# A change to a kernel

A Trainium2 kernel in raw Bass. Each change is traced through the code before it is run; then its result is given, and at the end why.

## The inputs

From the reference program:

~~~python
D_MODEL = 1024
BATCH = 1
SEQ = 1024
DEPTH = 1
SSD_HEADS = 8
SSD_HEAD_DIM = 64
SSD_INNER = SSD_HEADS * SSD_HEAD_DIM
SSD_GROUPS = 2
SSD_STATE = 128
SSD_CONV = 4
SSD_CHUNK = 128
SSD_XBC = SSD_INNER + 2 * SSD_GROUPS * SSD_STATE
DT_MIN = 0.001
DT_MAX = 0.1
MLA_HEADS = 8
MLA_NOPE = 64
MLA_ROPE = 32
MLA_QK = MLA_NOPE + MLA_ROPE
MLA_V = 64
MLA_Q_RANK = 256
MLA_KV_RANK = 128
MLA_INNER = MLA_HEADS * MLA_V
ROPE_THETA = 10000.0
ATTN_BLOCK = 128
MAX_POS_OFFSET = 4096
D_MIX = SSD_INNER + MLA_INNER
IN_SPLITS = (SSD_INNER, SSD_XBC, SSD_HEADS, MLA_Q_RANK, MLA_KV_RANK, MLA_ROPE)
D_IN_PROJ = sum(IN_SPLITS)
MOE_GROUPS = 4
MOE_EXPERTS_PER_GROUP = 8
MOE_EXPERTS = MOE_GROUPS * MOE_EXPERTS_PER_GROUP
MOE_TOP_K = 2
MOE_FF = 256
N_MOD = 6
EPS = 1e-6
kernel_name = "hymba_ssd_mla_hmoe_block"
~~~

The reference program's inputs, by name, type and shape:

~~~text
x: float32 [1, 1024, 1024]
c: float32 [1, 1024]
positions: int32 [1, 1024]
ada_w: float32 [1, 1024, 6144]
ada_b: float32 [1, 6144]
pre_norm_mix: float32 [1, 1024]
post_norm_mix: float32 [1, 1024]
pre_norm_ffn: float32 [1, 1024]
post_norm_ffn: float32 [1, 1024]
w_in: float32 [1, 1024, 1960]
conv_w: float32 [1, 4, 1024]
conv_b: float32 [1, 1024]
dt_bias: float32 [1, 8]
a_log: float32 [1, 8]
d_skip: float32 [1, 8]
ssd_norm: float32 [1, 512]
q_norm: float32 [1, 256]
w_uq: float32 [1, 256, 8, 96]
kv_norm: float32 [1, 128]
w_ukv: float32 [1, 128, 8, 128]
mla_out_norm: float32 [1, 512]
w_out: float32 [1, 1024, 1024]
w_group_router: float32 [1, 1024, 4]
b_group_router: float32 [1, 4]
w_expert_router: float32 [1, 1024, 32]
b_expert_router: float32 [1, 4, 8]
w_gate: float32 [1, 32, 1024, 256]
w_up: float32 [1, 32, 1024, 256]
w_down: float32 [1, 32, 256, 1024]
~~~

## The kernel

This version passes the check below. Parts that the changes do not touch are left out, as marked.

~~~python
import math
from contextlib import ExitStack
import numpy as np
import concourse.bass as bass
from concourse import mybir
F32 = mybir.dt.float32
BF16 = mybir.dt.bfloat16
I32 = mybir.dt.int32
ALU = mybir.AluOpType
ACT = mybir.ActivationFunctionType
AX_X = mybir.AxisListType.X
P = 128
# ... lines 13 to 18 left out
def hybrid_block(nc, x, c, positions, ada_w, ada_b, pre_norm_mix, post_norm_mix, pre_norm_ffn,
# ... lines 20 to 23 left out
    NT = T // P
    KC = D // P
# ... lines 26 to 41 left out
    NG, EPG = b_expert_router.shape[1:]
    E = NG * EPG
# ... lines 44 to 50 left out
    with ctx:
        def sem(name):
            return ctx.enter_context(nc.semaphore(name))
        at = [(nc.sbuf_base + 31) // 32 * 32]
# ... lines 55 to 59 left out
        ident = keep("ident", [P, P])
# ... lines 61 to 97 left out
        rstd = keep("rstd", [P, 8, NT])
# ... lines 99 to 101 left out
        rb_row = keep("rb_row", [P, NG + E])
# ... lines 103 to 105 left out
        HT = P // 2
        RING = 6
        NTILE = (E + 2 * T // HT) // 2
# ... lines 109 to 113 left out
        free_i = keep("free_i", [P, E], I32)
# ... lines 115 to 117 left out
        def place(name, off, shape, dt=F32):
            return nc.alloc_sbuf_tensor_at(name, shape, dt, offset=REGION + off)
        W_IN_B = KC * w_in.shape[2] * 4
        R_A = 0
# ... lines 122 to 124 left out
        R_U = R_Z + NT * IN_SSD * 4
# ... lines 126 to 178 left out
        SLIM = R_U + 8192
        slim = [place(f"slim{i}", SLIM + 256 * i, [P, NT, H]) for i in range(14)]
        dt_x, dt_abs, dt_e, dt_s, dt_z, dt_r, dt_m, dt_all, adt, acs, tot, dec_in, dec_out, dec_all = slim
        big = lambda name, off: place(name, off, [P, D])
        h2_T = place("h2_T", R_A + 81920, [P, KC, P])
        cat = big("cat", R_A + 86016)
        cat_T = [place(f"cat_T{i}", o, [P, KC, P]) for i, o in enumerate((R_A + 90112, R_S))]
        h2 = [big(f"h2_{i}", R_U + 4096 * i) for i in range(2)]
        x2 = [big(f"x2_{i}", R_S + 4096 * (i + 1)) for i in range(2)]
        y_sc = big("y_sc", R_S + 12288)
        h2_rows = nc.dram_tensor("h2_rows", [T, D], F32).ap()
        y_rows = nc.dram_tensor("y_rows", [2 * T, D], F32).ap()
        x2_rows = nc.dram_tensor("x2_rows", [T, D], F32).ap()
        mod_out = nc.dram_tensor("mod_out", [ada_w.shape[2] // (2 * D) - 1, 2 * D], F32).ap()
# ... lines 193 to 198 stand in the diff
        LANE = HT
        front = lambda name, off, shape: nc.alloc_sbuf_tensor_at(name, shape, F32, offset=FRONT + off)
        logits = front("logits", 0, [P, NT, NG + E])
        both = front("both", 1152, [P, NT, E])
        before = front("before", 2176, [P, NT, E])
        lm, cand = (front(f"lm{i}", 3200 + 128 * i, [P, E]) for i in range(2))
        g_max = front("top0", 3584, [P, NT])
        code = front("code", 3680, [P, 1])
        g_code, g_mask = (front(f"g_code{i}", 3712 + 32 * i, [P, NG]) for i in range(2))
        rev = front("rev", 3776, [P, E])
        rank, high, lane = (front(f"rank{i}", 3904 + 64 * i, [P, 2, NT]) for i in range(3))
        g_ex = front("g_ex", 4096, [P, NT, NG])
# ... lines 211 to 219 left out
        picked = place("picked", R_S + 20480, [P, 2, NT, E])
        prod = place("prod", R_S + 22528, [P, 2, NT, E])
        half_oh = place("half_oh", R_S + 12288, [P, 2, NT, 2 * NTILE])
        late = lambda name, i, shape: place(name, R_S + 4096 + 128 * i, shape)
        n_half, base_t, near32, incl, upto, off_row, off_hit = (late(f"late{i}", i, [P, E])[:, :] for i in range(7))
# ... lines 225 to 233 left out
        assert len(W_OFF) == RING and all(o % 32 == 0 for o in W_OFF) and E * 4 == 128
# ... lines 235 to 255 left out
        PS = ctx.enter_context(nc.psum_tensor("PS", [P, 8, HALF], F32))
        BANK = [PS[:, i, :] for i in range(8)]
# ... lines 258 to 262 left out
        NAMES = """c_loaded small_loaded masks_made x_loaded0 x_loaded1 x_loaded2 x_loaded3 x_loaded4 x_loaded5 x_loaded6 x_loaded7
            win_x_loaded0 win_x_loaded1 win_x_loaded2 win_x_loaded3 win_rest_loaded ada_loaded0 ada_loaded1 hs_dve win_hi_loaded
            first_loaded0 first_loaded1 first_loaded2 first_loaded3 first_loaded4 first_loaded5 first_loaded6 first_loaded7
            first_copied first_turned first_small ada_row_loaded rows_loaded c_ready ada_step acc_ready mod1_ready mod_rows_ready
            mod_summed sq_done rstd_done xn_done xT_done hT_act hT_dve unit_done unit_act unit_dve z_done z_read
            rest_done rest_read conv_done conv_silu consts_T consts_read angle_done trig_done c_sq_done
            w_up_loaded kpe_step kpe_spread cn_done cT_done cT_read rope_step kn_done kn_act kn_dve qn_done qn_act qn_dve
            kpeT_done kpe_act kpe_dve kpe_copied pad_zeroed qpe_done qpeT_done qpe_act qpe_dve v_done v_read
            qk_done max_done exp_done pT_done pT_dve pT_act pv_done inv_done o_copied oT_done o_read dt_pos dt_exp a_exp adt_done cums_done cums_read cums_exp ssd_xT ssd_cb ssd_rows
            ssd_diag ssd_off ssd_state ssd_cbm ssd_arg ssd_xd ssd_xsk ssd_m ssd_y1 ssd_prev ssd_b ssd_exp
            ssd_xds ssd_prevd ssd_y ssd_offr fold_pool fold_pe fold_dve w_out_loaded ssd_ysum y_sq_done cat_done catT_done catT_act catT_dve yo_done
            yo_sq y_out x_res_loaded0 x_res_loaded1 x2_done x2_sq h2_half h2_done h2_stored0 h2_stored1 h2T_done
            h2T_act h2T_dve lg_done lg_read w_r_loaded rt_both w_loaded0 w_loaded1 w_loaded2 w_loaded3 w_loaded4 w_loaded5 pool_step dve_step""".split()
        S = {n: sem(n) for n in NAMES}
        LATE = """tx_done tx_act tx_dve gu_done silu_done hid_done th_done th_read dn_done ye_act ye_dve ye_stored0
# ... lines 278 to 291 stand in the diff
        block_in = nc.Block()
        block = block_in.__enter__()
        ROW0 = 2 * D
        PARTS = ada_w.shape[2] // ROW0
        ada_v = ada_w[0].rearrange("(p k) n -> p k n", k=KC)
        first_v = ada_w[0][:, 0:ROW0].rearrange("(p k) (s q f) -> p k s q f", k=KC, s=2, q=NQ)
        win_v = w_in[0].rearrange("(k p) n -> p k n", p=P)
        XC0, XC1 = IN_SSD, IN_SSD + CH
        col = lambda v: v[0].rearrange("(p k) -> p k", k=v.shape[1] // P)
        rows = lambda v, n=P: v.partition_broadcast(n)
        def ada_place(n):
            return ada_later[n % 2], n % 2, (n - KC) // 2 + 1
# ... lines 304 to 315 left out
        def pe_rows(h):
            return slice(NOPE, QK) if h % 2 == 0 else slice(ROPE, NOPE)
        def nope_rows(h):
            return slice(h % 2 * NOPE, (h % 2 + 1) * NOPE)
# ... lines 320 to 324 left out
        def _(sp):
            def load_ada(n):
                part, k = n // KC, n % KC
# ... lines 328 to 330 left out
                sp.dma_start(buf[:, :], ada_v[:, k, part * ROW0:(part + 1) * ROW0]).then_inc(S[f"ada_loaded{i}"], 16)
            def load_x(t):
                sp.dma_start(x_in[t][:, :], x[0, t * P:(t + 1) * P, :]).then_inc(S[f"x_loaded{t}"], 16)
            def load_first(q, i):
                n, ks = 2 * q + i, slice(i * KC // 2, (i + 1) * KC // 2)
                for s_ in range(2):
                    sp.dma_start(ada_first[n][:, :, s_, :], first_v[:, ks, s_, q, :]).then_inc(S[f"first_loaded{n}"], 16)
            def load_win_x(q):
                ks = slice(q * KQ, (q + 1) * KQ)
# ... lines 340 to 349 left out
            for c0 in range(HALF, CH, CH // 4):
                c1 = c0 + CH // 4
                sp.dma_start(w_x[:, :, c0:c1], win_v[:, :, XC0 + c0:XC0 + c1]).then_inc(S["win_hi_loaded"], 16)
# ... lines 353 to 371 left out
            for part in range(PARTS - 1):
                sp.dma_start(mod_out[part].rearrange("(q n) -> q n", n=HALF), mod4[part][0:P:32, :]).then_inc(S["ada_row_loaded"], 16)
# ... lines 374 to 378 left out
            sp.dma_start(w_r[:, :, 0:NG], w_group_router[0].rearrange("(p k) n -> p k n", k=KC)).then_inc(S["w_r_loaded"], 16)
            sp.dma_start(w_r[:, :, NG:], w_expert_router[0].rearrange("(p k) n -> p k n", k=KC)).then_inc(S["w_r_loaded"], 16)
        pool_steps = [0]
        def inverse_root(pool, q, t, ready, value, n=1, done="rstd_done"):
            pool.wait_ge(ready, value)
            pool_steps[0] += 1
            pool.tensor_scalar(rstd[:, q:q + n, t], stat[:, q:q + n, t], EPS, None, ALU.add).then_inc(S["pool_step"], 1)
            pool.wait_ge(S["pool_step"], pool_steps[0])
            pool.tensor_tensor(rstd[:, q:q + n, t], rstd[:, q:q + n, t], minus_half[:, 0:n], ALU.pow)\
                .then_inc(S[done], 1)
        @block.gpsimd
        def _(pool):
# ... lines 391 to 403 left out
            pool.affine_select(out=ident[:, :], in_=ones[:, :], pattern=[[-1, P]], compare_op=ALU.is_equal,
# ... lines 405 to 417 left out
            for i, (part, v_) in enumerate(((0, post_norm_mix), (1, pre_norm_ffn), (1, post_norm_ffn))):
                for r in range(2):
                    c0 = (i == 2) * 2 + r
                    pool.dma_start(norm4[part][32 * c0:32 * (c0 + 1), :], rows(v_[0, r * HALF:(r + 1) * HALF], 32))\
# ... lines 422 to 455 left out
            pool.wait_ge(S["a_exp"], 1)
            link(pool.tensor_tensor(f(adt), f(dt_all), a_row[:, :].unsqueeze(1).to_broadcast([P, NT, H]), ALU.mult))
            pool.tensor_scalar(f(adt), f(adt), -1.0, None, ALU.mult).then_inc(S["adt_done"], 1)
            pool.wait_ge(S["w_r_loaded"], 32)
            pool.wait_ge(S["ada_row_loaded"], 16 * 4 * (PARTS - 1))
            for i, v in enumerate((B2, A2)):
                link(pool.tensor_tensor(fold[:, :, :], v[:, :].rearrange("p (j k) -> p k j", k=KC), ident[:, :].unsqueeze(1).to_broadcast([P, KC, P]), ALU.mult))
# ... lines 463 to 467 left out
            by_channel = lambda c0: modc[:, c0:c0 + KC].unsqueeze(2).to_broadcast([P, KC, NG + E])
            link(pool.tensor_tensor(fold_r[:, :, :], w_r[:, :, :], by_channel(0), ALU.mult))
# ... lines 470 to 473 left out
            pool.tensor_tensor(w_r[:, :, :], w_r[:, :, :], by_channel(KC), ALU.mult).then_inc(S["fold_pool"], 1)
        @block.scalar
        def _(act):
# ... lines 477 to 486 left out
            def raw_half(t):
                act.wait_ge(S["xT_done"], t + 1)
                act.activation(hT[:, 0:KC // 2, t * P:(t + 1) * P], BANK[t % 2 * 2].rearrange("p (k n) -> p k n", n=P), ACT.Copy)\
# ... lines 490 to 496 left out
            def unit_of(n):
                hh, ct = n // NCT, n % NCT
                act.wait_ge(S["unit_done"], n + 1)
                act.activation(xbc[:, ct, PAD + hh * HALF:PAD + (hh + 1) * HALF], BANK[4 + n % 4][:, :],
                               ACT.Copy).then_inc(S["unit_act"], 1)
# ... lines 502 to 517 left out
            act.dma_start(rb_row[:, 0:NG], rows(b_group_router[0])).then_inc(S["small_loaded"], 16)
            act.dma_start(rb_row[:, NG:], rows(b_expert_router[0].rearrange("g e -> (g e)"))).then_inc(S["small_loaded"], 16)
# ... lines 520 to 532 left out
            def latent_T(t):
                act.wait_ge(S["cT_done"], t + 1)
                cols, b = slice(t * P, (t + 1) * P), latent_bank(t)
                for k in range(QC):
                    act.activation(cT[:, k, cols], BANK[b][:, k * P:(k + 1) * P], ACT.Copy, scale=qn_col[:, k:k + 1])
                act.activation(cT[:, QC, cols], BANK[b][:, QC * P:RKC * P], ACT.Copy,
# ... lines 539 to 555 left out
            for hh in range(NH2):
                half = slice(hh * HALF, (hh + 1) * HALF)
                for p in range(PAIRS):
                    act.wait_ge(S["kn_done"], hh * PAIRS + p + 1)
                    act.activation(kT[2 * p][nope_rows(0), half], BANK[2 + p][nope_rows(0), :], ACT.Copy)\
# ... lines 561 to 563 left out
                for p in range(PAIRS):
# ... lines 565 to 567 left out
                    act.activation(qT[2 * p][nope_rows(0), half], BANK[2 + p][nope_rows(0), :], ACT.Copy, scale=SCALE)\
                        .then_inc(S["qn_act"], 1)
                if hh == 0:
                    for n in range(NH2):
                        act.wait_ge(S["kpeT_done"], n + 1)
                        act.activation(kT[0][pe_rows(0), n * HALF:(n + 1) * HALF], BANK[n][pe_rows(0), :], ACT.Copy)\
                            .then_inc(S["kpe_act"], 1)
                for t in range(hh * NT // 2, (hh + 1) * NT // 2):
                    act.wait_ge(S["v_done"], t + 1)
                    act.activation(v_sb[t][:, :, :], BANK[4 + t % 2].rearrange("p (h d) -> p h d", d=V), ACT.Copy)\
                        .then_inc(S["v_read"], 1)
                act.wait_ge(S["qpeT_done"], hh * NT // 2 + NT // 2)
                for j in (0, 2):
                    for g in range(2):
                        act.activation(qT[4 * g + j][pe_rows(j), half], BANK[6 + g][j * ROPE:(j + 1) * ROPE, :],
                                       ACT.Copy, scale=SCALE).then_inc(S["qpe_act"], 1)
            act.activation(a_row[:, :], a_row[:, :], ACT.Exp).then_inc(S["a_exp"], 1)
            for st in range(UNITS + 1):
# ... lines 586 to 588 left out
                if st < UNITS:
                    p, i, u = unit(st)
                    n, q, b = (i + 1) * P, st // (2 * QUAD), st % 2
                    act.wait_ge(S["max_done"], st + 1)
# ... lines 593 to 596 left out
                    act.activation(probs[b][:, 0:n], PS[:, 2 * b:2 * b + 2, :].rearrange("p a n -> p (a n)")[:, 0:n],
                                   ACT.Exp, bias=row_max[:, b:b + 1],
                                   accum_out=row_sum[:, q % 2, i % QUAD, u:u + 1]).then_inc(S["exp_done"], 1)
                if st >= 1 and unit(st - 1)[1] >= QUAD:
# ... lines 601 to 604 left out
                    act.activation(probsT[g % 4][:, HALF:n], BANK[5][:, 0:n - HALF], ACT.Copy).then_inc(S["pT_act"], 1)
        step_dve = [0]
        @block.vector
        def _(dve):
# ... lines 609 to 615 left out
            def normed(t):
                dve.wait_ge(S["rstd_done"], t + 1)
                dve.tensor_scalar(x_in[t][:, :], x_in[t][:, :], rstd[:, 0, t:t + 1], None, ALU.mult)\
# ... lines 619 to 623 left out
            def ada_chunk(n):
                part, k = n // KC, n % KC
                buf, i, loads = ada_place(n)
                dve.wait_ge(S[f"ada_loaded{i}"], 16 * loads)
                if k == 0:
                    if part > 1:
                        dve.wait_ge(S["mod_summed"], part - 1)
# ... lines 631 to 650 left out
            def first_scaled(q):
# ... lines 652 to 654 left out
                ks = slice(q * KQ, (q + 1) * KQ)
# ... lines 656 to 689 left out
            for o, quarter in ((sin_t, 0.0), (cos_t, 0.25)):
# ... lines 691 to 694 left out
                for part in (turn2, turn3):
                    link(dve.scalar_tensor_tensor(o[:, :, :], turn[:, :, :], -part, o[:, :, :], ALU.mult, ALU.add))
                link(dve.tensor_scalar(o[:, :, :], o[:, :, :], quarter * 2 * math.pi, 3.1415925, ALU.add, ALU.min))
                dve.tensor_scalar(o[:, :, :], o[:, :, :], -3.1415925, None, ALU.max).then_inc(S["angle_done"], 1)
            def add_bias_row(part):
                dve.wait_ge(S["ada_step"], (part + 1) * KC)
                dve.wait_ge(S["ada_row_loaded"], 16 * part)
                dve.tensor_tensor(acc[0:1, :], acc[0:1, :], ada_row[0:1, :], ALU.add).then_inc(S["acc_ready"], 1)
            def mod_rows(part):
                dve.wait_ge(S["rows_loaded"], 16 * 6)
                dve.wait_ge(S["mod_summed"], part)
                lo, hi = slice(0, P // 2), slice(P // 2, P)
                b, o, w = BANK[2], mod4[part - 1], norm4[part - 1]
                if part == 1:
# ... lines 709 to 746 left out
            def latent(t):
                dve.wait_ge(S["rstd_done"], NT + t + 1)
                cols = slice(t * P, (t + 1) * P)
                dve.tensor_scalar(c_n[:, 0:QC, cols], u2[:, t, 0:RQ].rearrange("p (n k) -> p k n", k=QC), rstd[:, 1, t:t + 1], None, ALU.mult)
                dve.tensor_scalar(c_n[:, QC, cols], u2[:, t, RQ:RQ + RKV], rstd[:, 2, t:t + 1], None, ALU.mult)\
# ... lines 752 to 788 left out
            for hh in range(NH2):
                half = slice(hh * HALF, (hh + 1) * HALF)
# ... lines 791 to 812 left out
            for st in range(UNITS + 5):
                if st < UNITS:
                    n, b = (unit(st)[1] + 1) * P, st % 2
                    dve.wait_ge(S["qk_done"], st + 1)
                    dve.tensor_reduce(row_max[:, b:b + 1], PS[:, 2 * b:2 * b + 2, :].rearrange("p a n -> p (a n)")[:, 0:n],
                                      AX_X, ALU.max, negate=True).then_inc(S["max_done"], 1)
# ... lines 819 to 823 left out
                    dve.tensor_copy(probsT[g % 4][:, 0:n], BANK[4][:, 0:n]).then_inc(S["pT_dve"], 1)
# ... lines 825 to 840 left out
        def _(pe):
            pe.wait_ge(S["masks_made"], 1)
            def x_T(t):
# ... lines 844 to 847 left out
                for k in range(KC):
                    last = pe.transpose(BANK[t % 2 * 2 + k // 4][:, k % 4 * P:(k % 4 + 1) * P], x_in[t][:, k * P:(k + 1) * P], ident[:, :])
# ... lines 850 to 861 left out
            def first_turn(q):
                pe.wait_ge(S["first_copied"], q + 1)
                pe.transpose(BANK[1 if q else 5][:, 0:P], mod_rows4[q][:, :], ident[:, :]).then_inc(S["first_turned"], 1)
            def warm(n):
                for _ in range(n):
                    pe.matmul(BANK[6][:, 0:P], ident[:, :], ones[:, :], start=True, stop=True)
# ... lines 868 to 874 left out
            pe.transpose(BANK[7][:, 0:3 * KC], first_rows[:, :], ident[0:3 * KC, 0:3 * KC]).then_inc(S["first_turned"], 1)
# ... lines 876 to 879 left out
            def mod_sum(part):
                pe.wait_ge(S["acc_ready"], part)
                if part == 1:
                    pe.wait_ge(S["hT_act"], NT)
                    pe.wait_ge(S["hT_dve"], NT)
                else:
                    pe.wait_ge(S["mod_rows_ready"], part - 1)
# ... lines 887 to 914 left out
            for n in range(4, NH2 * NCT):
                if n == 4:
# ... lines 917 to 920 left out
                    pe.transpose(BANK[0][:, 0:m], conv_rows[:, :], ident[0:m, 0:m])
                    pe.transpose(BANK[0][:, P:P + NT], pos_f[:, :], ident[0:NT, 0:NT]).then_inc(S["consts_T"], 1)
# ... lines 923 to 929 left out
            def latent_T(t):
# ... lines 931 to 935 left out
                for k in range(RKC):
                    last = pe.transpose(BANK[latent_bank(t)][:, k * P:(k + 1) * P], c_n[:, k, t * P:(t + 1) * P], ident[:, :])
# ... lines 938 to 976 left out
            def turned_query_pe(t):
# ... lines 978 to 981 left out
                for g in range(2):
                    last = pe.transpose(BANK[6 + g][:, t % 4 * P:(t % 4 + 1) * P], q_pe[t % 2][:, g * P:(g + 1) * P], ident[:, :])
                last.then_inc(S["qpeT_done"], 1)
            for hh in range(NH2):
# ... lines 986 to 993 left out
                if hh == 0:
                    pe.wait_ge(S["kpe_spread"], 1)
                    pe.wait_ge(S["cT_read"], NT)
                    for n in range(NH2):
                        for j in range(4):
                            last = pe.transpose(BANK[n][:, j * P:(j + 1) * P],
                                                k_rep[:, n * 4 + j, :, :].rearrange("p a d -> p (a d)"), ident[:, :])
# ... lines 1001 to 1028 left out
            for st in range(UNITS + 5):
                if st < UNITS:
# ... lines 1031 to 1036 left out
                    if st >= 2:
                        pe.wait_ge(S["exp_done"], st - 1)
                    for c0 in range(0, (i + 1) * P, HALF):
                        c1 = min(c0 + HALF, (i + 1) * P)
                        pe.matmul(BANK[2 * b + c0 // HALF][:, 0:c1 - c0], qT[h][0:depth(h), i * P:(i + 1) * P],
                                  kT[h][0:depth(h), c0:c1], start=True, stop=c1 < (i + 1) * P)
                    pe.matmul(BANK[2 * b + i // 4][:, i % 4 * P:(i % 4 + 1) * P], ident_b[:, :], causal_b[:, :],
                              start=False, stop=True).then_inc(S["qk_done"], 1)
# ... lines 1045 to 1059 left out
                if 1 <= st <= UNITS:
                    g, i = st - 1, unit(st - 1)[1]
                    pe.wait_ge(S["exp_done"], g + 1)
# ... lines 1063 to 1066 left out
                    for j in range(i + 1):
                        last = pe.transpose(BANK[4 + j // 4][:, j % 4 * P:(j % 4 + 1) * P],
                                            probs[g % 2][:, j * P:(j + 1) * P], ident[:, :])
                    last.then_inc(S["pT_done"], 1)
                for q in range(GROUPS):
                    if st == last_unit(q) + 4:
                        pe.wait_ge(S["o_copied"], q + 1)
                        for c in range(QUAD):
                            last = pe.transpose(BANK[6 + q % 2][:, c * P:(c + 1) * P], o_sb[q % 2][:, c * P:(c + 1) * P], ident[:, :])
# ... lines 1076 to 1096 left out
        EB = NG
# ... lines 1098 to 1104 left out
        def steps(eng, run):
            eng.wait_ge(S["pairs_made"], 1)
            n_steps = eng.snap(eng.value_load(free_i[0:1, E - 1:E], min_val=1, max_val=NTILE))
# ... lines 1108 to 1117 left out
        with nc.Block() as block:
            @block.sync
            def _(sp):
# ... lines 1121 to 1134 left out
                sp.dma_start(acs_rows.rearrange("c (h l) -> (c h) l", l=P), acs_T[:, :]).then_inc(S["acs_out"], 16)
                sp.wait_ge(S["acs_out"], 16)
# ... lines 1137 to 1168 left out
                sp.wait_ge(S["lg_done"], NT)
                load_down(sp, 5, 5)
                def landed(e):
                    for part in "wud":
                        sp.wait_ge(S[f"{part}_loaded{e % RING}"], 16 * (e // RING + 1))
                        sp.sem_inc(S[f"{part}_ready"], 1)
# ... lines 1175 to 1183 left out
                for e in range(RING, E):
# ... lines 1185 to 1195 left out
                landed(E - 2)
                landed(E - 1)
                used = last_step(E - RING + 2)
# ... lines 1199 to 1204 left out
                more = sp.snap(last_step(E - 1))
# ... lines 1206 to 1214 left out
                for h in range(D // HALF):
                    sp.wait_ge(S["o_done"], NT + h)
                    cols = slice(h * HALF, (h + 1) * HALF)
# ... lines 1218 to 1220 left out
            def _(pool):
# ... lines 1222 to 1257 left out
                pool.wait_ge(S["idx_read"], 1)
                gather(pool, 0)
                gather(pool, 1)
                def scatter(n):
                    b = n % 2
                    if n == 0:
                        pool.wait_ge(S["dst_read"], 1)
# ... lines 1265 to 1284 left out
            def _(pe):
# ... lines 1286 to 1291 left out
                pe.matmul(BANK[5][:, 0:NG + E], ones[:, :], fold_r[:, 0, :], start=True, stop=True).then_inc(S["fold_pe"], 1)
                def busy(bank, n):
                    for _ in range(n):
                        pe.matmul(BANK[bank][:, 0:P], ident[:, :], ones[:, :], start=True, stop=True)
# ... lines 1296 to 1307 left out
                def turned(ch):
                    if ch:
                        pe.wait_ge(S["ssd_prev"], ch)
                    for j in range(NX):
                        last = pe.transpose(BANK[0][:, j * P:(j + 1) * P], chan(j, ch), ident[:, :])
# ... lines 1313 to 1316 left out
                    for g in range(G):
                        pe.transpose(BANK[1][:, g * P:(g + 1) * P], chan(NX + g, ch), ident[:, :])
# ... lines 1319 to 1349 left out
                def cat_T_of(t):
# ... lines 1351 to 1359 left out
                    for k in range(KC):
                        last = pe.transpose(BANK[4 + k // 4][:, k % 4 * P:(k % 4 + 1) * P], cat[:, k::KC], ident[:, :])
# ... lines 1362 to 1376 left out
                        last = pe.matmul(BANK[out_bank(t) + j], cat_T[t % 2][:, k, :],
                                         w_out_sb[:, k, j * HALF:(j + 1) * HALF], start=(k == 0), stop=(k == KC - 1))
                        if m == 2 * KC - 1:
                            last.then_inc(S["yo_done"], 1)
                def h2_T_of(t):
                    pe.wait_ge(S["x2_done"], t + 1)
                    pe.wait_ge(S["catT_act"], min(t + 3, NT))
                    pe.wait_ge(S["catT_dve"], min(t + 3, NT))
                    if t:
                        pe.wait_ge(S["lg_read"], t)
                    for k in range(KC):
                        last = pe.transpose(BANK[4 + k // 4][:, k % 4 * P:(k % 4 + 1) * P], x2[t % 2][:, k::KC], ident[:, :])
# ... lines 1389 to 1394 stand in the diff
                        if k == KC // 2:
                            pe.wait_ge(S["h2T_act"], t + 1)
                        last = pe.matmul(BANK[4][:, 0:NG + E], h2_T[:, k, :], w_r[:, k, :], start=(k == 0), stop=(k == KC - 1))
                    last.then_inc(S["lg_done"], 1)
                for t in range(-3, NT):
                    if t == -2 or t == -1:
                        busy(7, 6)
                    if tile(t + 2):
                        diagonal(t + 2)
                    if t == -1:
                        busy(7, 4)
                    if tile(t + 3):
                        turned(t + 3)
                        decay_rows(t + 3, 0)
                    if t == -2:
                        busy(7, 7)
                    if t == -1:
                        cat_T_of(0)
# ... lines 1413 to 1421 stand in the diff
                        pe.wait_ge(S["cums_read"], 2)
                        busy(7, 5)
                    if tile(t + 3):
                        decay_rows(t + 3, 1)
                    if tile(t + 1):
                        project(t + 1, 4, 8)
# ... lines 1428 to 1436 stand in the diff
                        project(t + 1, 12, 14)
                    if 0 <= t < NT - 2:
                        h2_T_of(t)
                    if tile(t + 1):
                        project(t + 1, 14, 16)
                pe.wait_ge(S["rt_both"], NT - 1)
                pe.matmul(BANK[2][:, 0:(NT - 1) * E], tri_lt[:, :], both[:, 0:NT - 1, :].rearrange("p t e -> p (t e)"), start=True, stop=False)
                pe.matmul(BANK[2][:, 0:(NT - 1) * E], ones[:, :], before[:, 0:NT - 1, :].rearrange("p t e -> p (t e)"), start=False, stop=True)\
                    .then_inc(S["rank_early"], 1)
                pe.wait_ge(S["y_out"], NT - 1)
                for j in range(D // HALF):
                    pe.matmul(BANK[6 + j], ident[:, :], B2[:, j * HALF:(j + 1) * HALF], start=True, stop=False)
                busy(3, 10)
                h2_T_of(NT - 1)
                route(NT - 1)
                pe.wait_ge(S["h2_scaled"], 1)
                for j in range(D // HALF):
                    last = pe.matmul(BANK[6 + j], h2_diag[:, :], y_sc[:, j * HALF:(j + 1) * HALF], start=False, stop=True)
                last.then_inc(S["h2_sum"], 1)
                busy(5, 2)
                for b in (2, 3):
                    pe.matmul(BANK[b][:, 0:E], ones[:, :], before[:, NT - 1, :], start=True, stop=False)
                pe.wait_ge(S["rt_both"], NT)
                pe.matmul(BANK[2][:, 0:E], ones[:, :], both[:, NT - 1, :], start=False, stop=True).then_inc(S["counts_done"], 1)
                pe.matmul(BANK[3][:, 0:E], tri_lt[:, :], both[:, NT - 1, :], start=False, stop=True).then_inc(S["ranks_done"], 1)
                busy(5, 14)
                pe.wait_ge(S["h2_done"], NT)
                for i, (j, t0, t1) in enumerate(SLOT_PARTS):
                    pe.wait_ge(S["slots_done"], i + 1)
                    pe.wait_ge(S["lanes_scaled"], j + 1)
# ... lines 1467 to 1469 left out
                last.then_inc(S["idx_done"], 1)
                busy(5, 24)
                def tokens_T(n, lower):
                    if lower:
                        pe.wait_ge(S[f"xg_loaded{n % 2}"], 16 * (n // 2 + 1))
                    for k in range(KC // 2) if lower else range(KC // 2, KC):
                        last = pe.transpose(BANK[k // 4][:, k % 4 * P:(k % 4 + 1) * P], x_g[n % 2][:, k::KC], ident[:, :])
# ... lines 1477 to 1479 left out
                def gate_up(n, w):
# ... lines 1481 to 1487 left out
                    for s_ in range(2):
# ... lines 1489 to 1492 left out
                        for k in range(KC):
# ... lines 1494 to 1496 left out
                            for u in range(2):
                                rows_ = slice(u * HT, (u + 1) * HT)
# ... lines 1499 to 1501 left out
                def hidden_T(n):
                    if n:
                        pe.wait_ge(S["th_read"], FC * n)
                    for k in range(FC):
                        pe.wait_ge(S["hid_done"], FC * n + k + 1)
                        pe.transpose(BANK[HID_BANK[k]][:, 0:P], hid[n % 2][:, k, :], ident[:, :]).then_inc(S["th_done"], 1)
                def down(n, w):
# ... lines 1509 to 1516 left out
                    for j in range(D // HALF):
                        for k in range(FC):
                            if j == 0 and k:
                                pe.wait_ge(S["th_read"], FC * n + k + 1)
                            for u in range(2):
                                rows_ = slice(u * HT, (u + 1) * HT)
# ... lines 1523 to 1554 left out
            def _(act):
# ... lines 1556 to 1559 left out
                def b_of(ch):
# ... lines 1561 to 1563 left out
                    act.activation(b_tok[ch % 2][:, :], BANK[1][:, 0:G * P], ACT.Copy).then_inc(S["ssd_b"], 1)
# ... lines 1565 to 1579 left out
                def cat_half(t):
# ... lines 1581 to 1583 left out
                    for k in range(KC // 2):
                        last = act.activation(cat_T[t % 2][:, k, :], BANK[4][:, k * P:(k + 1) * P], ACT.Copy, scale=cat_gain[:, k:k + 1])
                    last.then_inc(S["catT_act"], 1)
                def out_square(t):
                    act.wait_ge(S["yo_done"], t + 1)
                    act.wait_ge(S["y_sq_done"], min(2 * (t + 2), 2 * NT))
                    if t:
                        act.wait_ge(S["x2_sq"], t)
                    act.activation(junk[:, :], PS[:, out_bank(t):out_bank(t) + 2, :].rearrange("p a n -> p (a n)"),
                                   ACT.Square, scale=D ** -0.5, accum_out=stat[:, 5, t:t + 1]).then_inc(S["yo_sq"], 1)
                def x2_square(t):
                    act.wait_ge(S["x2_done"], t + 1)
                    act.wait_ge(S["yo_sq"], t + 1)
                    act.wait_ge(S["y_sq_done"], min(2 * (t + 3), 2 * NT))
                    act.activation(junk[:, :], x2[t % 2][:, :], ACT.Square, scale=D ** -0.5,
                                   accum_out=stat[:, 6, t:t + 1]).then_inc(S["x2_sq"], 1)
# ... lines 1600 to 1613 stand in the diff
                        y_squares(t + 2)
                    if tile(t):
                        x2_square(t)
                    if tile(t + 3):
                        exp_of(t + 3, 0)
                        exp_of(t + 3, 1)
                    if t == -2:
                        y_squares(0)
                    if tile(t + 2) and t >= -1:
# ... lines 1623 to 1628 stand in the diff
                        last = act.activation(lane_v[:, j, t, :], lane_oh[:, j, t, :], ACT.Copy, scale=v_tab[:, j, t:t + 1])
                    last.then_inc(S["lanes_scaled"], 1)
                    if j == 0:
                        act.wait_ge(S["h2_sum"], 1)
                        act.wait_ge(S["h2_stored1"], 16 * (NT // 2 - 1))
                        act.activation(h2[1][:, :], PS[:, 6:8, :].rearrange("p a n -> p (a n)"), ACT.Copy).then_inc(S["h2_done"], 1)
                act.wait_ge(S["route_act"], 1)
                act.activation(g_ex[:, :, :], g_ex[:, :, :], ACT.Exp).then_inc(S["router_exp"], 1)
                act.wait_ge(S["route_act"], 2)
                act.activation(e2[:, :], e2[:, :], ACT.Exp).then_inc(S["router_exp"], 1)
                def tx(n):
                    b = n % 2
# ... lines 1641 to 1643 left out
                    act.activation(xg_T[b][:, 0:KC // 2, :], BANK[0].rearrange("p (k n) -> p k n", n=P), ACT.Copy)\
# ... lines 1645 to 1651 left out
                def y_of(n):
# ... lines 1653 to 1656 left out
                    act.activation(y_e[b][:, 0:HALF], BANK[5], ACT.Copy).then_inc(S["ye_act"], 1)
                def source(n):
                    w = slot_of(act, 2 * n + 1)
                    return w, act.value_load(pair_i[2 * n + 1:2 * n + 2, 1:2], min_val=1, max_val=E)
                def nearer(n, w, need):
# ... lines 1662 to 1665 left out
                    act.activation(near_gu[:, 0, 0:half], w[:, 0:half], ACT.Copy).then_inc(S["near_half"], 1)
                    act.activation(near_gu[:, 0, half:], w[:, half:2 * half], ACT.Copy).then_inc(S["near_gu_act"], 1)
                    act.wait_ge(S["u_ready"], need)
                    act.sem_inc(S["u_here"], 1)
                def nearer_down(n, w, need):
                    act.wait_ge(S["d_ready"], need)
                    act.sem_inc(S["d_here"], 1)
                    if n:
                        act.wait_ge(S["dn_done"], n)
                    act.activation(near_dn[0][:, :], w[:, 2 * KC * FF + 0 * D:2 * KC * FF + 1 * D], ACT.Copy).then_inc(S["near_dn_act"], 1)
# ... lines 1676 to 1693 left out
                def scaled(t):
                    act.wait_ge(S[f"yg_loaded{t}"], 16)
                    act.activation(y_sum[t][:, :], y_g[t][:, 0, :], ACT.Copy, scale=wts[:, 0, t:t + 1])\
# ... lines 1697 to 1710 left out
            def _(dve):
# ... lines 1712 to 1725 left out
                dve.tensor_tensor(rb_row[:, :], BANK[5][:, 0:NG + E], rb_row[:, :], ALU.add).then_inc(S["fold_dve"], 1)
# ... lines 1727 to 1785 left out
                def joined(t):
# ... lines 1787 to 1789 left out
                    dve.tensor_scalar(cat[:, 0:IN_SSD], zs[:, t, :], rstd[:, 3, t:t + 1], None, ALU.mult)
                    dve.tensor_scalar(cat[:, IN_SSD:], y_mla[:, t, :], rstd[:, 4, t:t + 1], None, ALU.mult)\
# ... lines 1792 to 1799 left out
                def scaled_out(t):
                    dve.wait_ge(S["rstd_yo"], t + 1)
                    yb = PS[:, out_bank(t):out_bank(t) + 2, :].rearrange("p a n -> p (a n)")
                    dve.scalar_tensor_tensor(y_sc[:, :], yb, rstd[:, 5, t:t + 1], G1[:, :], ALU.mult, ALU.mult)\
                        .then_inc(S["y_out"], 1)
                def x2_of(t):
                    dve.wait_ge(S["y_out"], t + 1)
                    dve.wait_ge(S[f"x_res_loaded{t % 2}"], 16 * (t // 2 + 1))
                    dve.tensor_tensor(x2[t % 2][:, :], y_sc[:, :], x2[t % 2][:, :], ALU.add).then_inc(S["x2_done"], 1)
                def h2_of(t):
                    dve.wait_ge(S["rstd_x2"], t + 1)
                    if t >= 2:
                        dve.wait_ge(S[f"h2_stored{t % 2}"], 16 * (t // 2))
                    dve.scalar_tensor_tensor(h2[t % 2][:, :], x2[t % 2][:, :], rstd[:, 6, t:t + 1], A2[:, :], ALU.mult, ALU.mult)\
                        .then_inc(S["h2_half"], 1)
                def shifted(t):
                    dve.wait_ge(S["h2_half"], t + 1)
                    dve.tensor_tensor(h2[t % 2][:, :], h2[t % 2][:, :], B2[:, :], ALU.add).then_inc(S["h2_done"], 1)
# ... lines 1818 to 1830 stand in the diff
                    lg = logits[:, t, 0:NG]
                    link(dve.tensor_reduce(g_max[:, t:t + 1], lg, AX_X, ALU.max))
                    link(dve.scalar_tensor_tensor(g_code[:, :], lg, g_max[:, t:t + 1], rev[:, 0:NG], ALU.is_equal, ALU.mult))
                    link(dve.tensor_reduce(code[:, :], g_code[:, :], AX_X, ALU.max))
                    link(dve.tensor_scalar(g_mask[:, :], g_code[:, :], code[:, :], NEG, ALU.is_lt, ALU.mult))
                    link(dve.tensor_tensor(lm[:, :].rearrange("p (g e) -> p g e", e=EPG), logits[:, t, EB:].rearrange("p (g e) -> p g e", e=EPG),
                                           g_mask[:, :].unsqueeze(2).to_broadcast([P, NG, EPG]), ALU.add))
                    link(dve.max(top8[:, t, :], lm[:, :]))
                    link(dve.max_index(at8[:, :], top8[:, t, :], lm[:, :]))
                    link(dve.tensor_copy(cand[:, 0:2], at8[:, 0:2]))
                    for j in range(2):
                        ins = dve.tensor_scalar(picked[:, j, t, :], iota_row[:, 0:E], cand[:, j:j + 1], None, ALU.is_equal)
# ... lines 1843 to 1848 left out
                def own_rank(t0, t1, b):
                    n = t1 - t0
                    rk = BANK[b][:, 0:n * E].rearrange("p (t e) -> p t e", e=E)
# ... lines 1852 to 1855 left out
                def own_lane(t0, t1):
                    r, hi, lo = (v[:, :, t0:t1] for v in (rank, high, lane))
                    link(dve.tensor_scalar(hi, r, HT / 2 - 0.5, FAR * HT, ALU.subtract, ALU.add))
                    link(dve.scalar_tensor_tensor(lo, hi, FAR * HT, r, ALU.subtract, ALU.subtract, reverse1=True))
                EARLY_T = NT - 1
                def lanes(j):
                    dve.tensor_tensor(lane_oh[:, j, 0:EARLY_T, :], iota_row[:, 0:LANE].unsqueeze(1).to_broadcast([P, EARLY_T, LANE]),
                                           lane[:, j, 0:EARLY_T].unsqueeze(2).to_broadcast([P, EARLY_T, LANE]), ALU.is_equal)\
                        .then_inc(S["lanes_made"], 1)
# ... lines 1865 to 1867 left out
                for t in range(-3, NT):
# ... lines 1869 to 1897 left out
                    if tile(t + 3):
                        arg_of(t + 3, 1)
                        masked(t + 3, 0)
                    if tile(t + 2) and t >= -1:
                        cat_half(t + 2)
                    if tile(t + 3):
                        masked(t + 3, 1)
                    if 0 < t + 3 < NT:
                        y_off(t + 3)
                    if 0 <= t + 3 < NT - 1:
                        state_of(t + 3)
                    if t == -2:
                        joined(0)
                    if t == -1:
                        dve.memset(before[:, 0, :], 0.0)
                        for j in range(2):
                            dve.tensor_scalar(v_tab[:, j, :], tok_id[:, :], 2.0, float(1 + j), ALU.mult, ALU.add)
                        dve.tensor_scalar(rev[:, :], iota_row[:, 0:E], -1.0, 64.0, ALU.mult, ALU.add).then_inc(S["rev_made"], 1)
                    if 1 <= t < NT - 1:
                        if t == 1:
                            dve.wait_ge(S["rev_made"], 1)
                        choose(t - 1)
                    if 0 <= t < NT - 2:
                        h2T_half(t)
                    if t == NT - 2:
                        logits_of(t)
                        choose(t)
                def mark(ins):
                    step_dve[0] += 1
                    ins.then_inc(S["dve_step"], 1)
# ... lines 1928 to 1933 left out
                dve.tensor_scalar(h2_diag[:, :], ident[:, :], rstd[:, 6, NT - 1:NT], None, ALU.mult).then_inc(S["h2_scaled"], 1)
# ... lines 1935 to 1941 left out
                dve.wait_ge(S["counts_done"], 1)
                halves = mark(dve.tensor_scalar(n_half, BANK[2][:, 0:E], 1.0, 1.0 / HT, ALU.max, ALU.mult))
                dve.wait_ge(S["ranks_done"], 1)
                for j in range(2):
                    hits = mark(dve.tensor_tensor(prod[:, j, NT - 1, :], picked[:, j, NT - 1, :], BANK[3][:, 0:E], ALU.mult))
# ... lines 1947 to 1954 left out
                upper = mark(dve.tensor_scalar(hi, r, HT / 2 - 0.5, FAR * HT, ALU.subtract, ALU.add))
# ... lines 1956 to 1958 left out
                lower = mark(dve.scalar_tensor_tensor(lo, hi, FAR * HT, r, ALU.subtract, ALU.subtract, reverse1=True))
                after(based)
                of_base = mark(dve.tensor_tensor(prod[:, :, :, :].rearrange("p j t e -> p (j t) e"), picked[:, :, :, :].rearrange("p j t e -> p (j t) e"),
                                                 base_t.unsqueeze(1).to_broadcast([P, 2 * NT, E]), ALU.mult))
# ... lines 1963 to 1966 left out
                link(dve.scalar_tensor_tensor(flat2(half_j), flat2(high), 1.0 / HT, flat2(base_j), ALU.mult, ALU.add))
                dve.wait_ge(S["h2_done"], NT)
                for j, t0, t1 in SLOT_PARTS:
                    dve.tensor_tensor(half_oh[:, j, t0:t1, :], iota_row[:, 0:2 * NTILE].unsqueeze(1).to_broadcast([P, t1 - t0, 2 * NTILE]),
                                      half_j[:, j, t0:t1].unsqueeze(2).to_broadcast([P, t1 - t0, 2 * NTILE]), ALU.is_equal)\
                        .then_inc(S["slots_done"], 1)
                dve.wait_ge(S["idx_done"], 1)
# ... lines 1974 to 1976 left out
                dve.tensor_scalar(idx_i[:, :], put_i[:, :], 1, 2 * T - 1, ALU.logical_shift_right, ALU.bitwise_and).then_inc(S["idx_read"], 1)
                dve.tensor_scalar(dst_i[:, :], put_i[:, :], 4 * T - 1, None, ALU.bitwise_and).then_inc(S["dst_read"], 1)
                dve.tensor_tensor(g_ex[:, :, :], logits[:, :, 0:NG], wide(g_max, NG), ALU.subtract).then_inc(S["route_act"], 1)
                dve.tensor_tensor(e2[:, :], top8[:, :, 1], top8[:, :, 0], ALU.subtract).then_inc(S["route_act"], 1)
# ... lines 1981 to 1986 left out
                link(dve.tensor_scalar(he_f, he_f, float(E - 1), None, ALU.min))
                link(dve.scalar_tensor_tensor(off_hit, iota_row[:, 0:E], he_f, off_row, ALU.is_equal, ALU.mult))
# ... lines 1989 to 1995 left out
                dve.wait_ge(S["router_exp"], 2)
# ... lines 1997 to 2028 left out
                def nearer(n, w):
                    dve.wait_ge(S["u_here"], n + 1)
# ... lines 2031 to 2033 left out
                def nearer_down(n, w):
                    dve.wait_ge(S["d_here"], n + 1)
# ... lines 2036 to 2057 left out
                for n, t in enumerate(PE_TILES):
                    last = dve.tensor_tensor(w_diag[:, 2 * n:2 * n + 2, :], ident[:, :].unsqueeze(1).to_broadcast([P, 2, P]),
# ... lines 2060 to 2066 left out
                for t in range(NT):
# ... lines 2068 to 2071 left out
                    dve.scalar_tensor_tensor(y, pe_sum(t) if t in PE_TILES else y, rstd[:, 7, t:t + 1], G2[:, :], ALU.mult, ALU.mult)\
# ... lines 2073 to 2076 left out
                    for h in range(1 if t < NT - 1 else D // HALF):
                        cols = slice(0, D) if t < NT - 1 else slice(h * HALF, (h + 1) * HALF)
# ... lines 2079 to 2099 left out
~~~

## The check

Each version is built for the chip and then run in the instruction-level simulator with its race detector on. The run must end, and the outputs must be finite and agree with the reference within bounds. A version can fail by a data race, a semaphore race, a deadlock, NaN or inf, wrong values, a read of memory that it has not written, or a refusal by the build. The simulator fills memory that was never written with NaN and refuses most reads of bytes that still belong to an earlier tile.

## Change 1, to the kernel above

~~~diff
--- before.py
+++ after.py
@@ -193,6 +193,8 @@
         acs_rows = nc.dram_tensor("acs_rows", [NT, H * P], F32).ap()
         acs_T = place("acs_T", SLIM, [NH, P])
         PE_ROWS = 2
+        NL = NG + E
+        lgT = place("lgT", SLIM, [P, P])
         w_r = place("w_r", SLIM + 14 * 256, [P, KC, NG + E])
         fold = place("fold", R_U + 4096, [P, KC, P])
         fold_r = place("fold_r", R_U + 4096, [P, KC, NG + E])
@@ -278,14 +280,14 @@
             ye_stored1 w_ready tx_half x2_stored0 x2_stored1 x2_back near_half near_gu_act near_gu_dve near_dn_act near_dn_dve pair_step pairs_made xg_loaded0 xg_loaded1 ya_scaled ysum_done ysum_sq o_scaled o_done o_stored yg_loaded0 yg_loaded1 yg_loaded2
             yg_loaded3 yg_loaded4 yg_loaded5 yg_loaded6 yg_loaded7 moe_stored w_diag ysum_pe
             rstd_y rstd_yo rstd_x2 rank_early rev_made gate_done u_loaded0 u_loaded1 u_loaded2 u_loaded3 u_loaded4 u_loaded5
-            d_loaded0 d_loaded1 d_loaded2 d_loaded3 d_loaded4 d_loaded5 u_ready d_ready u_here d_here router_exp route_act ranks_done slots_done idx_done idx_read dst_read lanes_made lanes_scaled x2T_half counts_done h2_scaled h2_sum acs_out rows_here0 rows_here1""".split()
+            d_loaded0 d_loaded1 d_loaded2 d_loaded3 d_loaded4 d_loaded5 u_ready d_ready u_here d_here router_exp route_act ranks_done slots_done idx_done idx_read dst_read lanes_made lanes_scaled x2T_half counts_done h2_scaled h2_sum acs_out lgT_done lgT_read rows_here0 rows_here1""".split()
         EARLY = """x_loaded0 x_loaded1 win_x_loaded0 win_rest_loaded ada_loaded0 ada_loaded1 first_loaded2 ada_row_loaded
             first_loaded0 first_loaded1 first_loaded3 first_loaded4 first_loaded5 first_loaded6 first_loaded7 first_copied first_turned
             c_ready ada_step acc_ready mod1_ready mod_rows_ready mod_summed sq_done xn_done xT_done hT_act
             hT_dve unit_done unit_act unit_dve z_done z_read rest_done rest_read conv_done conv_silu consts_T
             consts_read kpe_step kpe_spread cn_done cT_done cT_read rope_step kn_done kn_act kn_dve qn_done qn_act qn_dve
             kpeT_done kpe_act kpe_dve kpe_copied pad_zeroed qpe_done qpeT_done qpe_act qpe_dve v_done v_read w_up_loaded trig_done c_sq_done angle_done
-            x_loaded2 x_loaded3 x_loaded4 x_loaded5 x_loaded6 x_loaded7 win_x_loaded1 win_x_loaded2 win_x_loaded3 qk_done max_done exp_done
+            a_exp w_r_loaded x_loaded2 x_loaded3 x_loaded4 x_loaded5 x_loaded6 x_loaded7 win_x_loaded1 win_x_loaded2 win_x_loaded3 qk_done max_done exp_done
             pT_done pT_dve pT_act pv_done oT_done""".split()
         S.update({new: S[old] for new, old in zip(LATE, EARLY, strict=False)})
         assert len(LATE) <= len(EARLY)
@@ -1389,6 +1391,22 @@
                         if k == KC // 2 - 1:
                             last.then_inc(S["x2T_half"], 1)
                     last.then_inc(S["h2T_done"], 1)
+                def route_halves(t):
+                    pe.wait_ge(S["h2T_dve"], t + 1)
+                    pe.wait_ge(S["h2T_act"], t + 1)
+                    if t:
+                        pe.wait_ge(S["lgT_read"], t)
+                    for k in range(KC // 2):
+                        for u in range(2):
+                            last = pe.matmul(BANK[4][u * HT:u * HT + NL, 0:P], w_r[:, u * KC // 2 + k, :], h2_T[:, u * KC // 2 + k, :],
+                                             start=(k == 0), stop=(k == KC // 2 - 1))
+                    last.then_inc(S["lgT_done"], 1)
+                def turned_logits(t):
+                    pe.wait_ge(S["lgT_read"], t + 1)
+                    for u in range(2):
+                        part = slice(u * HT, u * HT + NL)
+                        last = pe.matmul(BANK[4][:, P:P + NL], lgT[part, :], ident[part, part], start=(u == 0), stop=(u == 1))
+                    last.then_inc(S["lg_done"], 1)
                 def route(t):
                     pe.wait_ge(S["h2T_dve"], t + 1)
                     for k in range(KC):
@@ -1413,9 +1431,11 @@
                         busy(7, 4)
                         pe.wait_ge(S["w_out_loaded"], 16)
                     if 1 <= t < NT - 1:
-                        route(t - 1)
+                        route_halves(t - 1)
                     if tile(t + 1):
                         project(t + 1, 0, 4)
+                    if 1 <= t < NT - 1:
+                        turned_logits(t - 1)
                     if t == NT - 2:
                         h2_T_of(t)
                     if t == -3:
@@ -1428,9 +1448,11 @@
                     if tile(t + 2) and t >= -1:
                         cat_T_of(t + 2)
                     if t == NT - 2:
-                        route(t)
+                        route_halves(t)
                     if tile(t + 1):
                         project(t + 1, 8, 12)
+                    if t == NT - 2:
+                        turned_logits(t)
                     if tile(t + 3):
                         states(t + 3)
                     if tile(t + 1):
@@ -1600,14 +1622,24 @@
                 def h2T_half(t):
                     act.wait_ge(S["h2T_done"], t + 1)
                     if t:
-                        act.wait_ge(S["lg_done"], t)
+                        act.wait_ge(S["lgT_done"], t)
                     act.activation(h2_T[:, KC // 2:, :], BANK[5].rearrange("p (k n) -> p k n", n=P), ACT.Copy)\
                         .then_inc(S["h2T_act"], 1)
+                def logits_copied(t):
+                    act.wait_ge(S["lgT_done"], t + 1)
+                    if t:
+                        act.wait_ge(S["lg_done"], t)
+                    for u in range(2):
+                        part = slice(u * HT, u * HT + NL)
+                        last = act.activation(lgT[part, :], BANK[4][part, 0:P], ACT.Copy)
+                    last.then_inc(S["lgT_read"], 1)
                 for t in range(-3, NT):
                     if tile(t):
                         out_square(t)
                     if tile(t + 3):
                         b_of(t + 3)
+                    if 1 <= t < NT - 1:
+                        logits_copied(t - 1)
                     if t == -1:
                         cat_half(0)
                     if tile(t + 2) and t >= -1:
@@ -1623,6 +1655,8 @@
                         cat_half(t + 2)
                     if tile(t):
                         h2T_half(t)
+                    if t == NT - 2:
+                        logits_copied(t)
                 for j in range(2):
                     act.wait_ge(S["lanes_made"], j + 1)
                     for t in range(NT - 1):
@@ -1818,13 +1852,14 @@
                 def h2T_half(t):
                     dve.wait_ge(S["x2T_half"], t + 1)
                     if t:
-                        dve.wait_ge(S["lg_done"], t)
+                        dve.wait_ge(S["lgT_done"], t)
                     dve.tensor_copy(h2_T[:, 0:KC // 2, :], BANK[4].rearrange("p (k n) -> p k n", n=P))\
                         .then_inc(S["h2T_dve"], 1)
                 def logits_of(t):
                     dve.wait_ge(S["lg_done"], t + 1)
                     dve.wait_ge(S["rstd_x2"], t + 1)
-                    dve.scalar_tensor_tensor(logits[:, t, :], BANK[4][:, 0:NG + E], rstd[:, 6, t:t + 1], rb_row[:, :], ALU.mult, ALU.add)\
+                    c0 = P if t < NT - 1 else 0
+                    dve.scalar_tensor_tensor(logits[:, t, :], BANK[4][:, c0:c0 + NL], rstd[:, 6, t:t + 1], rb_row[:, :], ALU.mult, ALU.add)\
                         .then_inc(S["lg_read"], 1)
                 def choose(t):
                     dve.wait_ge(S["lg_read"], t + 1)
~~~

### Trace

1. The hunks in order.
- Hunk 1: `NL = NG + E` = 36, and `lgT` [128,128] F32, 512 bytes at SLIM.
- Hunk 2: LATE gains `lgT_done lgT_read`; EARLY gains `a_exp w_r_loaded`.
- Hunk 3: PE gets `route_halves` (BANK[4], columns 0:128, partitions 0:36 and 64:100) and `turned_logits` (BANK[4], columns 128:164).
- Hunks 4 and 5: calls for tiles 0..5, then tile 6, around `project`; `route` stays for tile 7.
- Hunks 6 and 7: act's `h2T_half` waits `lgT_done`; new `logits_copied`, called after `b_of`, and at the end of t = 6.
- Hunk 8: dve's `h2T_half` waits `lgT_done`; `logits_of` reads from column 128 unless t = 7.

2. Semaphore aliasing: does the positional zip still pair safely? Counting LATE: `acs_out` is 80th, `lgT_done` 81, `lgT_read` 82, `rows_here0` 83, `rows_here1` 84. Counting EARLY: `angle_done` 66, `a_exp` 67, `w_r_loaded` 68, `x_loaded2` 69, `exp_done` 80, `pT_done` 81, `pT_dve` 82, `pT_act` 83, `pv_done` 84, `oT_done` 85. So 84 <= 85 and the assert holds. The new pairs include `router_exp` on `a_exp` and `route_act` on `w_r_loaded`. In the first block act increments `a_exp` once and pool waits for it; `w_r_loaded` gets two DMA increments and pool waits 32. Both are spent there, and no printed line of the second block uses either old name. The clearing is left out; it serves the other paired EARLY names too.

3. Does `lgT` land on live bytes? It covers slim[0] and slim[1], `dt_x` and `dt_abs`, and `acs_T` at the same offset. `h2` ends at R_U + 8192 = SLIM, `fold` ends there as well, and `w_r` starts at SLIM + 3584. `acs_T` leaves by DMA, and sp waits `acs_out` 16 before going on; `lgT` is first written at t = 1, many tiles of chunk work later, which depends on the returned rows. The consumers' waits are left out. The names in slim[0:2] are already overwritten by `acs_T` on its rows. The ring offsets W_OFF are also unseen, but `w_r`, nearby, must stay whole until the last route.

4. Shapes of `route_halves`. lhsT is `w_r[:, u * KC // 2 + k, :]`, [128,36]; rhs is `h2_T[:, same, :]`, [128,128]; the output is [36,128]. With KC = 8, u = 0 covers k = 0..3 and u = 1 covers 4..7. The start partitions are 0 and 64, legal column tiles. Could one `start` wipe the other's sum? 36 columns round up to two quadrants, so the u = 0 group owns 0..63 and u = 1 owns 64..127. The Trainium skill's PSUM page says groups in different quadrants of one bank are independent. The question closes there.

5. `turned_logits`: lhsT is `lgT[part, :]`, [36,128]; rhs is `ident[part, part]`, a 36 by 36 identity at 0 and at 64; the output is [128,36]. The first clears the bank's bits and overwrites, the second adds, so the logits are the sum of both halves. act writes exactly rows 0:36 and 64:100, so no unwritten row is read. The act copies start at partition 64 with 36 rows, inside the tensor.

6. The two matmuls of step 5 stand at row tiles 0 and 64 and write one bank, all quadrants, with no wait between. The PSUM page states that different row tiles may not write one bank at the same time and that this raises a collision on silicon. That is a real hazard of the chip. Whether the simulator's detector separates PE instructions by row tile, the Trainium skill does not say; matmuls do start and complete in program order. This stays a risk towards a data race.

7. BANK[4] between engines, middle trip t = 3. `route_halves(2)` waits `h2T_dve` 3, so dve has read the bank, and `h2T_act` 3. act's `logits_copied(2)` waits `lgT_done` 3. PE meanwhile runs `project(4, 0, 4)` into out_bank; `turned_logits(2)` waits `lgT_read` 3, then dve reads after `lg_done` 3. `h2_T_of(3)` waits `lg_read` 3. `cat_T_of(5)` rewrites the bank in between; its waits are left out, but `lg_read` still counts one per tile. No overlap appears in printed lines.

8. Reuse of `h2_T` and `lgT`. Both `h2T_half` wait `lgT_done` t, after the last reader of the old `h2_T`. `logits_copied(t)` waits `lg_done` t, after the last reader of old `lgT`. At t = 7 `lgT_done` has reached 7, for tiles 0..6. `route(7)` brings `lg_done` to 8 and leaves its result at column 0, which `c0` = 0 reads.

9. Deadlock on act? First trip t = 1: act runs `out_square(1)` (needs `project(1)`, issued in t = 0), `b_of(4)` (needs `turned(4)`, before `route_halves(0)` on PE), then `logits_copied(0)`. `route_halves(0)` on PE needs `h2T_act` 1, given at the end of act's t = 0. Last, t = 6: `logits_copied(5)`; later `h2T_half(6)` then `logits_copied(6)`, while PE issues `h2_T_of(6)`, `route_halves(6)`, `project`, `turned_logits(6)`. No cycle.

10. Deadlock through dve? `lg_done` t now comes after `project(t+1, 0, 4)`. If that waits for `y_out` t+1 because the out banks are reused, and dve issues `logits_of(t-1)` before `scaled_out(t)`, the engines block each other. Lines 1362 to 1376 and 1869 to 1897, which would decide, are left out. If `scaled_out(t)` is issued first, `y_out` needs only `out_square(t)`, which act issues before `logits_copied(t-1)`, and the path is free. Not settled by printed lines.

11. Weighing. Counts, shapes, bits and buffer reuse close. Two risks remain: the order of dve's `logits_of` against `project`'s wait, which would hang, and the row-tile pair of step 6. Neither is shown to fail. The riskiest new access is PE's write of columns 128:164 beside act's read of the same bank, closed by `pe.wait_ge(S["lgT_read"], t + 1)`. The forecast is a pass, with a hang as the next most likely result.

Verdict before the run: it passes the check (chance of passing: 60 in 100).

### Result

The version failed with a data race.

~~~text
PsumBankConflict: PSUM bank conflict (core 0): PE WRITE(PS) and the earlier PE WRITE(PS) both use PSUM bank 4, partitions 0-31, and nothing orders them: the earlier instruction is PE instruction #1563 and engine PE is only synchronized with PE instructions through #1558. PSUM collision: two Tensor Engine matmuls from different row tiles (stationary operands at SBUF partitions 0 and 64, tiling mode 64x128) write the same PSUM bank quadrant (partitions 0-127 and 0-127) without ordering. The PE array runs different row tiles of one tiling mode concurrently; on trn2 this is NRT error 1004 (PSUM_COLLISION) at 4 or more fp32 columns per matmul and silently wrong sums at 1-2 columns.
Prior Instruction I-5512 :  PE Matmult wait:S[pT_dve]>=1 out=[dt.float32@PS_set+2176:[[4096, 128], [1, 36]]] in=[dt.float32@ident_49_set:[[128, 36], [1, 36]], dt.float32@lgT_220_set:[[128, 36], [1, 128]]] start_tensor_calc=True stop_tensor_calc=False tile_size=(64, 128) tile_position=(0, 0) 
Current Instruction I-5513 :  PE Matmult out=[dt.float32@PS_set+2176:[[4096, 128], [1, 36]]] in=[dt.float32@ident_49_set+8256:[[128, 36], [1, 36]], dt.float32@lgT_220_set+8192:[[128, 36], [1, 128]]] start_tensor_calc=False stop_tensor_calc=True tile_size=(64, 128) tile_position=(64, 0)  update:S[lg_done]++1
~~~

## Trying a fix

Step 6 found it: `turned_logits` issues its `u == 0` and `u == 1` matmuls from partitions 0 and 64 into PSUM bank 4, columns 128:164 (byte offset 2176 is bank 4 plus 128 columns). The message confirms that PE instruction #1563 is unordered, PE being synchronized only through #1558.

~~~diff
--- before.py
+++ after.py
@@ -1407,4 +1407,7 @@
                         part = slice(u * HT, u * HT + NL)
                         last = pe.matmul(BANK[4][:, P:P + NL], lgT[part, :], ident[part, part], start=(u == 0), stop=(u == 1))
+                        if u == 0:
+                            last.then_inc(S["lgT_done"], 1)
+                            pe.wait_ge(S["lgT_done"], 2 * t + 2)
                     last.then_inc(S["lg_done"], 1)
                 def route(t):
@@ -1623,9 +1626,9 @@
                     act.wait_ge(S["h2T_done"], t + 1)
                     if t:
-                        act.wait_ge(S["lgT_done"], t)
+                        act.wait_ge(S["lgT_done"], 2 * t - 1)
                     act.activation(h2_T[:, KC // 2:, :], BANK[5].rearrange("p (k n) -> p k n", n=P), ACT.Copy)\
                         .then_inc(S["h2T_act"], 1)
                 def logits_copied(t):
-                    act.wait_ge(S["lgT_done"], t + 1)
+                    act.wait_ge(S["lgT_done"], 2 * t + 1)
                     if t:
                         act.wait_ge(S["lg_done"], t)
@@ -1853,5 +1856,5 @@
                     dve.wait_ge(S["x2T_half"], t + 1)
                     if t:
-                        dve.wait_ge(S["lgT_done"], t)
+                        dve.wait_ge(S["lgT_done"], 2 * t - 1)
                     dve.tensor_copy(h2_T[:, 0:KC // 2, :], BANK[4].rearrange("p (k n) -> p k n", n=P))\
                         .then_inc(S["h2T_dve"], 1)
~~~

PE now waits for the first matmul's completion before the second adds to it. `lgT_done` counts two per tile: 2t + 1 after `route_halves(t)`, 2t + 2 after the first half of `turned_logits(t)`. All three consumers follow that count, and tile 7 asks for 13, which `route_halves(6)` gives. No semaphore pair is added. The remaining risk is the order of `logits_of` against `project`, which the first fault may have hidden; a pass is more likely. Chance of passing: 76 in 100.

The patched version passed the check.

The pass confirms that a completion wait between the two halves of `turned_logits` orders the PE writes; the patched version was not run on a chip. It cures the fault, keeps the change whole, and gives up the overlap of the two matmuls. The cause's "byte offset 2176" is false: `PS_set+2176` counts fp32 elements, 4 × 512 + 128.

## Why change 1 failed

The deciding rule is on the Trainium skill's PSUM page: different row tiles may not write one bank × quadrant at the same time, and software must order them. Before the change, `route` used all 128 rows for each logits matmul, so there was one row tile and queue order was enough. A chip would be harmed too: at 36 fp32 columns the page gives error 1004.

The trace in hindsight. Step 6 found the exact pair and called it "a real hazard of the chip", then kept it only as a risk, in doubt whether the simulator's detector tells row tiles apart. It leaned on "matmuls do start and complete in program order". The PSUM page reports the collision measured between two TensorE writes of different row tiles, so that order does not protect them. `part = slice(u * HT, u * HT + NL)` on both operands, one output and no wait between settled it before the run.

Step 5's "so the logits are the sum of both halves" holds only if the two writes do not collide. Step 11's "Neither is shown to fail" is false, and it called PE's write of columns 128:164 beside act's read the riskiest access. That read is closed by the wait; the second PE write was not.

Step 4 holds: those matmuls use column tiles 0 and 64 in disjoint quadrants, and the patched version keeps them. Step 10's possible hang did not occur: the patched version keeps the same order of `project`, `turned_logits` and `logits_of`, and its run ended.

To carry over. When a change splits a contraction into matmuls whose operands start at different partitions, check whether they write the same PSUM bank and quadrants. Such row tiles of one tiling mode need an ordering wait or an explicit drain, separate banks or quadrants, or one row tile for both (such as one full-height matmul), because issue order on the PE queue does not keep them apart.
